# A change to a kernel

A Trainium2 kernel in Tile. Each change is traced through the code before it is run; then its result is given, and at the end why.

## The inputs

From the reference program:

~~~python
D_MODEL = 2048
BATCH = 1
SEQ = 256
DEPTH = 1
MIX_WIDTH = D_MODEL // 2
N_BRANCHES = 3
EPS = 1e-6
CHUNK = 128
GM_WIDTH = MIX_WIDTH
GM_GROUP_CH = 128
GM_GROUPS = GM_WIDTH // GM_GROUP_CH
S5_WIDTH = MIX_WIDTH
S5_GROUP_CH = 16
S5_GROUPS = S5_WIDTH // S5_GROUP_CH
S5_STATE = 64
DT_MIN = 1e-3
DT_MAX = 1e-1
SB_WIDTH = MIX_WIDTH
SB_HEAD_DIM = 128
SB_HEADS = SB_WIDTH // SB_HEAD_DIM
SB_BLOCK = 128
PROJ_COLS = 2 * GM_WIDTH + S5_WIDTH + 3 * SB_WIDTH + N_BRANCHES * D_MODEL
D_FF = 4 * D_MODEL
kernel_name = "hybrid_gated_gmlp_s5_stickbreak"
~~~

The reference program's inputs, by name, type and shape:

~~~text
x: float32 [1, 256, 2048]
norm1_g: float32 [1, 2048]
w_in: float32 [1, 2048, 12288]
b_gate: float32 [1, 3, 2048]
gm_norm_g: float32 [1, 1024]
gm_w_s: float32 [1, 8, 128, 128]
gm_b_s: float32 [1, 8, 128]
s5_lambda_re: float32 [1, 64, 64]
s5_lambda_im: float32 [1, 64, 64]
s5_log_dt: float32 [1, 64]
s5_b_re: float32 [1, 64, 64, 16]
s5_b_im: float32 [1, 64, 64, 16]
s5_c_re: float32 [1, 64, 16, 64]
s5_c_im: float32 [1, 64, 16, 64]
s5_d: float32 [1, 1024]
s5_w_glu: float32 [1, 1024, 1024]
s5_b_glu: float32 [1, 1024]
w_branch: float32 [1, 3, 1024, 2048]
w_out: float32 [1, 2048, 2048]
norm2_g: float32 [1, 2048]
w_mlp_in: float32 [1, 2048, 8192]
w_mlp_out: float32 [1, 8192, 2048]
final_g: float32 [2048]
~~~

## The kernel

This version passes the check below.

~~~python
import math
from contextlib import ExitStack
import numpy as np
import concourse.bass as bass
import concourse.tile as tile
from concourse import mybir
from concourse._compat import with_exitstack
F32 = mybir.dt.float32
F32R = mybir.dt.float32r
I32 = mybir.dt.int32
AF = mybir.ActivationFunctionType
ALU = mybir.AluOpType
AX = mybir.AxisListType
P = 128
D = 2048
T = 256
NT = T // P
KT = D // P
MIX = 1024
MT = MIX // P
FF = 8192
NPAIR = 32
EPS = 1e-6
NACT = 32
NWARM = 6
NWARM2 = 3
NRAW = 4
MANUAL = [getattr(mybir.EngineType, n) for n in ("PE", "DVE", "Activation", "SP")]
UNIT_NS = 2560.0
NCRED = 2
MAGIC = 12582912.0
C_G1, C_G2, C_BG, C_GM, C_D, C_GLU = 0, 16, 32, 80, 88, 96
NCOLS = 104
class Split:
    def __init__(self, ctx, nkt, name):
        self.ctx, self.name = ctx, name
        self.t = [None] * (nkt // 2)
    def pair(self, i):
        if self.t[i] is None:
            self.t[i] = self.ctx.a4([P, 2, 2, T], F32R, f"{self.name}{i}")
        return self.t[i]
    def hi(self, kt):
        return self.pair(kt // 2)[:, kt % 2, 0, :]
    def lo(self, kt):
        return self.pair(kt // 2)[:, kt % 2, 1, :]
class Ctx:
    pass
class Metered:
    def __init__(self, eng):
        self.eng, self.spent = eng, 0.0
    def __getattr__(self, name):
        fn = getattr(self.eng, name)
        def call(*a, **kw):
            o = kw.get("out", a[0] if a else None)
            n = 1
            for d in o.shape[1:]:
                n *= d
            if name == "tensor_reduce":
                n = 16
            fast = name in ("tensor_scalar", "memset", "tensor_copy")
            self.spent += (180 if n <= 128 else 65) + n * (0.52 if fast else 1.042)
            return fn(*a, **kw)
        return call
@with_exitstack
def hybrid_trunk(
    ctx: ExitStack,
    tc: tile.TileContext,
    x: bass.AP,
    w_in: bass.AP,
    w_br: bass.AP,
    w_out: bass.AP,
    w_glu: bass.AP,
    w_m1: bass.AP,
    w_m2: bass.AP,
    cols: bass.AP,
    final_g: bass.AP,
    gm_ws: bass.AP,
    gm_bs: bass.AP,
    s5_par: bass.AP,
    s5_b: bass.AP,
    s5_c: bass.AP,
    out: bass.AP,
):
    nc = tc.nc
    V, S, G, PE = Metered(nc.vector), nc.scalar, nc.gpsimd, nc.tensor
    ctx.enter_context(tc.manual_schedule(engines=set(MANUAL)))
    const = ctx.enter_context(tc.tile_pool(name="const", bufs=1))
    acts = ctx.enter_context(tc.tile_pool(name="acts", bufs=NACT))
    wraw = ctx.enter_context(tc.tile_pool(name="wraw", bufs=NRAW))
    whi = ctx.enter_context(tc.tile_pool(name="whi", bufs=4))
    wlo = ctx.enter_context(tc.tile_pool(name="wlo", bufs=4))
    s5w = ctx.enter_context(tc.tile_pool(name="s5w", bufs=2))
    dram = ctx.enter_context(tc.tile_pool(name="dram", bufs=1, space=bass.MemoryType.DRAM))
    ps_mm = ctx.enter_context(tc.tile_pool(name="ps_mm", bufs=4, space=bass.MemoryType.PSUM))
    ps_sd = ctx.enter_context(tc.tile_pool(name="ps_sd", bufs=4, space=bass.MemoryType.PSUM))
    env = Ctx()
    def a4(shape, dt, name):
        return acts.tile(shape, dt, tag="a4", name=name)
    env.a4 = a4
    def cst(shape, name, dt=F32):
        return const.tile(shape, dt, tag=name, name=name)
    def t2k(shape, name):
        return s5w.tile(shape, F32, tag="t2k", name=name)
    def side(name):
        return ps_sd.tile([P, 512], F32, tag="sd", name=name)
    units = []
    def add_units(src, g, k0, k1):
        r = []
        for ku in range(k0, k1):
            r.append(len(units))
            units.append(src[g, ku])
        return r
    plan = []
    for kind, i, g in (("s5", 0, 4), ("s5", 1, 5), ("q", 0, 6), ("k", 0, 8), ("v", 0, 10),
                       ("q", 1, 7), ("k", 1, 9), ("v", 1, 11),
                       ("vg", 0, 2), ("vg", 1, 3), ("u", 0, 0), ("u", 1, 1)):
        plan.append((kind, i, add_units(w_in, g, 0, 8)))
    for d in range(4):
        for n in (2, 0):
            plan.append((f"gate{n}", d, add_units(w_in, 12 + 4 * n + d, 0, 8)))
            plan.append((f"br{n}", d, add_units(w_br[n], d, 0, 4)))
    for d in range(4):
        plan.append(("gate1", d, add_units(w_in, 12 + 4 + d, 0, 8)))
    for i in range(2):
        plan.append(("glu", i, add_units(w_glu, i, 0, 4)))
    for d in range(4):
        plan.append(("br1", d, add_units(w_br[1], d, 0, 4)))
    for i in range(4):
        plan.append(("out", i, add_units(w_out, i, 0, 8)))
    for q in range(4):
        for i in range(4):
            plan.append(("m1", (q, i), add_units(w_m1, 4 * q + i, 0, 8)))
        for i in range(4):
            plan.append(("m2", (q, i), add_units(w_m2, i, 8 * q, 8 * q + 8)))
    raws, loaded = [], {}
    def dma_to(n, parts=1):
        while len(raws) <= min(n, len(units) - 1):
            u = len(raws)
            raw = wraw.tile([P, 2, 512], F32, tag="raw", name=f"raw{u}")
            w = 2 // parts
            for k in range(0, 2, w):
                nc.sync.dma_start(raw[:, k:k + w, :], units[u][:, k:k + w, :])
            raws.append(raw)
    nconv = [0]
    def conv_to(n, parts=1):
        while nconv[0] <= min(n, len(units) - 1):
            u = nconv[0]
            dma_to(u)
            raw = raws[u]
            raws[u] = None
            if u >= len(units) - 4:
                hi, lo = (a4([P, 2, 512], F32R, f"{n_}{u}") for n_ in ("hi", "lo"))
            else:
                hi = whi.tile([P, 2, 512], F32R, tag="hi", name=f"hi{u}")
                lo = wlo.tile([P, 2, 512], F32R, tag="lo", name=f"lo{u}")
            w = 2 // parts
            for j in range(parts):
                k = slice(j * w, j * w + w)
                S.copy(hi[:, k, :], raw[:, k, :])
                V.tensor_sub(lo[:, k, :], raw[:, k, :], hi[:, k, :].bitcast(F32))
            loaded[u] = (hi, lo)
            nconv[0] += 1
    BAR = "bar"
    tasks = []
    credit = [0.0]
    def pump():
        credit[0] = min(credit[0] + UNIT_NS - V.spent, NCRED * UNIT_NS)
        V.spent = 0.0
        for ent in list(tasks):
            while credit[0] > V.spent:
                try:
                    c = next(ent[1])
                except StopIteration:
                    tasks.remove(ent)
                    break
                if c == BAR:
                    break
    def drain(name):
        for ent in list(tasks):
            if ent[0] == name:
                for _ in ent[1]:
                    pass
                tasks.remove(ent)
    def spawn(name, gen, front=True):
        tasks.insert(0 if front else len(tasks), (name, gen))
    slot = [0]
    late = []
    def flush():
        due = [f for n, f in late if n <= slot[0]]
        late[:] = [e for e in late if e[0] > slot[0]]
        for f in due:
            f()
    def later(n, f):
        late.append((slot[0] + n, f))
    def begin_unit(u, lead):
        dma_to(u + 5)
        conv_to(u + lead)
        flush()
        return loaded.pop(u)
    def end_unit():
        pump()
        slot[0] += 1
    def run_T(us, src, evac, lead=3, mid=None, delay=1):
        ps = [ps_mm.tile([P, 2, T], F32, tag="mm", name=f"mm{us[0]}_{b}") for b in range(2)]
        nk = len(us)
        for i, u in enumerate(us):
            hi, lo = begin_unit(u, lead)
            for nb in range(4):
                po = ps[nb // 2][:, nb % 2, :]
                for k in range(2):
                    kt = 2 * i + k
                    wh = hi[:, k, nb * P:(nb + 1) * P]
                    PE.matmul(po, lhsT=wh, rhs=src.hi(kt), start=kt == 0 and nb % 2 == 0, stop=False)
                    PE.matmul(po, lhsT=wh, rhs=src.lo(kt), start=False, stop=False)
                if nb == 1 and mid is not None:
                    mid(i)
            for nb in range(4):
                po = ps[nb // 2][:, nb % 2, :]
                for k in range(2):
                    kt = 2 * i + k
                    PE.matmul(po, lhsT=lo[:, k, nb * P:(nb + 1) * P], rhs=src.hi(kt), start=False,
                              stop=kt == 2 * nk - 1 and nb % 2 == 1)
            if i == nk - 1:
                for b in range(2):
                    late.append((slot[0] + delay, lambda b=b: evac(b, ps[b])))
                flush()
            end_unit()
    def run_N(us, src, evac):
        ps = [ps_mm.tile([P, 512], F32, tag="mm", name=f"mm{us[0]}_{tt}") for tt in range(NT)]
        nk = len(us)
        for i, u in enumerate(us):
            hi, lo = begin_unit(u, 3)
            for part in range(2):
                for tt in range(NT):
                    for k in range(2):
                        kt = 2 * i + k
                        xh = src.hi(kt)[:, tt * P:(tt + 1) * P]
                        xl = src.lo(kt)[:, tt * P:(tt + 1) * P]
                        if part == 0:
                            PE.matmul(ps[tt], lhsT=xh, rhs=hi[:, k, :], start=kt == 0, stop=False)
                            PE.matmul(ps[tt], lhsT=xl, rhs=hi[:, k, :], start=False, stop=False)
                        else:
                            PE.matmul(ps[tt], lhsT=xh, rhs=lo[:, k, :], start=False,
                                      stop=kt == 2 * nk - 1)
            if i == nk - 1:
                for tt in range(NT):
                    late.append((slot[0] + 1, lambda tt=tt: evac(tt, ps[tt])))
            end_unit()
    def run_last(us, src, evac):
        w = []
        nk = len(us)
        for tt, c0, c1 in ((0, 0, 512), (1, 0, 256), (1, 256, 512)):
            ps = ps_mm.tile([P, 512], F32, tag="mm", name=f"mml{tt}_{c0}")
            po = ps[:, 0:c1 - c0]
            for kt in range(2 * nk):
                if kt % 2 == 0 and tt == 0:
                    w.append(begin_unit(us[kt // 2], 7))
                    slot[0] += 1
                hi, lo = (t[:, kt % 2, c0:c1] for t in w[kt // 2])
                xh = src.hi(kt)[:, tt * P:(tt + 1) * P]
                xl = src.lo(kt)[:, tt * P:(tt + 1) * P]
                PE.matmul(po, lhsT=xh, rhs=hi, start=kt == 0, stop=False)
                PE.matmul(po, lhsT=xh, rhs=lo, start=False, stop=False)
                PE.matmul(po, lhsT=xl, rhs=hi, start=False, stop=kt == 2 * nk - 1)
            evac(tt, c0, c1, po)
    def inv_rms(ss, n, name):
        w = ss.shape[1]
        s = cst([P, w], name + "_s")
        V.tensor_reduce(out=s, in_=ss, axis=AX.X, op=ALU.add)
        V.tensor_scalar(out=s, in0=s, scalar1=1.0 / n, scalar2=EPS, op0=ALU.mult, op1=ALU.add)
        r = cst([P, w], name + "_r")
        G.tensor_tensor(r, s, mhalf[:, 0:w], ALU.pow)
        return r
    def sumsq(src, acc, junk):
        S.activation(junk, src, AF.Square, accum_out=acc)
    def split1(dst, kt, src):
        S.copy(dst.hi(kt), src)
        V.tensor_sub(dst.lo(kt), src, dst.hi(kt).bitcast(F32))
    def split2(dst, i, src):
        t = dst.pair(i)
        S.copy(t[:, :, 0, :], src)
        V.tensor_sub(t[:, :, 1, :], src, t[:, :, 0, :].bitcast(F32))
    def transposes(chunk, half, name):
        pts = []
        for j in range(2):
            pt = side(f"{name}_{j}")
            for tt in range(NT):
                PE.transpose(pt[:, tt * P:(tt + 1) * P],
                             chunk[:, tt, (2 * half + j) * P:(2 * half + j + 1) * P], ident)
            pts.append(pt)
        return pts
    def split_scaled(pts, dst, kt0, gcol):
        for j, pt in enumerate(pts):
            kt = kt0 + j
            sc = colv[:, gcol + kt:gcol + kt + 1]
            S.activation(dst.hi(kt), pt[:, :T], AF.Copy, scale=sc)
            V.scalar_tensor_tensor(out=dst.lo(kt), in0=pt[:, :T], scalar=sc,
                                   in1=dst.hi(kt).bitcast(F32), op0=ALU.mult, op1=ALU.subtract)
    xt = [a4([P, NT, 512], F32, f"x{c}") for c in range(4)]
    def load_x(c, lo=0, hi=512):
        nc.sync.dma_start(xt[c][:, :, lo:hi],
                          x[:, c * 512 + lo:c * 512 + hi].rearrange("(a p) c -> p a c", p=P))
    load_x(0, 0, 256)
    dma_to(0, parts=2)
    load_x(0, 256, 512)
    dma_to(1)
    load_x(1)
    dma_to(2)
    load_x(2)
    dma_to(3)
    load_x(3)
    mhalf = cst([P, NT], "mhalf")
    V.memset(mhalf, -0.5)
    S.copy(cst([P, NT], "warm"), mhalf)
    colv = cst([P, NCOLS], "colv")
    S.dma_start(colv, cols)
    par = cst([P, 3, NPAIR], "par")
    S.dma_start(par, s5_par)
    ones = cst([P, P], "ones")
    G.memset(ones, 1.0)
    ident = cst([P, P], "ident")
    G.affine_select(out=ident, in_=ones, pattern=[[1, P]], compare_op=ALU.is_equal,
                    fill=0.0, base=0, channel_multiplier=-1)
    nones = cst([P, P], "nones")
    G.memset(nones, -1.0)
    ntri = cst([P, P], "ntri")
    G.affine_select(out=ntri, in_=nones, pattern=[[-1, P]], compare_op=ALU.is_gt,
                    fill=0.0, base=0, channel_multiplier=1)
    pw = side("pwarm")
    wz = cst([P, P], "wz")
    V.memset(wz, 0.0)
    def warm(n):
        for i in range(n):
            PE.matmul(pw[:, 0:P], lhsT=wz, rhs=wz, start=True, stop=True)
    warm(NWARM)
    xs = Split(env, KT, "xs")
    ss1 = cst([P, NT, 4], "ss1")
    ssv = cst([P, NT, 2], "ssv")
    ss2 = cst([P, NT, 4], "ss2")
    ss3 = cst([P, NT, 5], "ss3")
    V.memset(ss3, 0.0)
    rbc = cst([P, T], "rbc")
    r1 = []
    def x_half(i):
        c, half = divmod(i, 2)
        pt = transposes(xt[c], half, f"xt{i}")
        if i == 0:
            warm(NWARM2)
        split_scaled(pt, xs, 2 * i, C_G1)
    def norm1_sums():
        for c in range(4):
            for tt in range(NT):
                sumsq(xt[c][:, tt, :], ss1[:, tt, c:c + 1], xt[c][:, tt, :])
            yield BAR
        yield from norm1_rows()
    def norm1_rows():
        r1.append(inv_rms(ss1, D, "r1"))
        yield BAR
        diag = [t2k([P, P], f"diag{tt}") for tt in range(NT)]
        for tt in range(NT):
            V.tensor_scalar(out=diag[tt], in0=ident, scalar1=r1[0][:, tt:tt + 1], scalar2=None, op0=ALU.mult)
        yield BAR
        pr = side("prow")
        for tt in range(NT):
            PE.matmul(pr[:, tt * P:(tt + 1) * P], lhsT=ones, rhs=diag[tt], start=True, stop=True)
        yield BAR
        S.copy(rbc, pr[:, :T])
    s5x = [a4([P, 4, T], F32, f"s5x{i}") for i in range(2)]
    gs = Split(env, MT, "gs")
    ud = dram.tile([P, MT, 2, T], F32R, name="ud")
    bd = dram.tile([P, MT, 2, 2 * P], F32R, name="bd")
    st = {}
    def s5_split_b():
        for i in range(2):
            br = a4([P, 4, 2 * P], F32, f"br{i}")
            S.dma_start(br, s5_b[:, 4 * i:4 * i + 4])
            yield BAR
            yield BAR
            hi = a4([P, 4, 2 * P], F32R, f"bh{i}")
            lo = a4([P, 4, 2 * P], F32R, f"bl{i}")
            S.copy(hi, br)
            V.tensor_sub(lo, br, hi.bitcast(F32))
            yield 1135
            yield BAR
            G.dma_start(bd[:, 4 * i:4 * i + 4, 0, :], hi)
            G.dma_start(bd[:, 4 * i:4 * i + 4, 1, :], lo)
    def s5_split_u(i):
        hi = a4([P, 4, T], F32R, f"uh{i}")
        lo = a4([P, 4, T], F32R, f"ul{i}")
        S.copy(hi, s5x[i])
        V.tensor_sub(lo, s5x[i], hi.bitcast(F32))
        yield 1135
        yield BAR
        G.dma_start(ud[:, 4 * i:4 * i + 4, 0, :], hi)
        G.dma_start(ud[:, 4 * i:4 * i + 4, 1, :], lo)
    def dve_exp(dst, src, name):
        sh = list(src.shape)
        def tmp(n, dt=F32):
            return s5w.tile(sh, dt, tag="e" + n, name=f"{name}_{n}", bufs=1)
        xc, n, r, p, n1 = tmp("x"), tmp("n"), tmp("r"), tmp("p"), tmp("m")
        V.tensor_scalar(out=xc, in0=src, scalar1=-104.0, scalar2=89.0, op0=ALU.max, op1=ALU.min)
        V.tensor_scalar(out=n, in0=xc, scalar1=1.4426950408889634, scalar2=MAGIC, op0=ALU.mult, op1=ALU.add)
        V.tensor_scalar(out=n, in0=n, scalar1=-MAGIC, scalar2=None, op0=ALU.add)
        V.scalar_tensor_tensor(out=r, in0=n, scalar=-0.693359375, in1=xc, op0=ALU.mult, op1=ALU.add)
        V.scalar_tensor_tensor(out=r, in0=n, scalar=2.12194440e-4, in1=r, op0=ALU.mult, op1=ALU.add)
        yield 500
        V.tensor_scalar(out=p, in0=r, scalar1=1.0 / 5040, scalar2=None, op0=ALU.mult)
        for f in (720, 120, 24, 6, 2, 1):
            V.scalar_tensor_tensor(out=p, in0=p, scalar=1.0 / f, in1=r, op0=ALU.add, op1=ALU.mult)
        V.tensor_scalar(out=p, in0=p, scalar1=1.0, scalar2=None, op0=ALU.add)
        yield 800
        V.tensor_scalar(out=n1, in0=n, scalar1=0.5, scalar2=MAGIC, op0=ALU.mult, op1=ALU.add)
        V.tensor_scalar(out=n1, in0=n1, scalar1=-MAGIC, scalar2=None, op0=ALU.add)
        V.tensor_sub(n, n, n1)
        for i, m in enumerate((n1, n)):
            e = tmp(f"i{i}", I32)
            V.tensor_scalar(out=e, in0=m, scalar1=8388608.0, scalar2=127.0 * 8388608.0,
                            op0=ALU.mult, op1=ALU.add)
            V.tensor_mul(p if i == 0 else dst, p, e.bitcast(F32))
        yield 700
    def s5_prep():
        lre, lim, ldt = par[:, 0, :], par[:, 1, :], par[:, 2, :]
        sh = [P, NPAIR]
        def tl(n):
            return cst(sh, "s5_" + n)
        dt, mag, a, b = tl("dt"), tl("mag"), tl("a"), tl("b")
        yield from dve_exp(dt, ldt, "edt")
        V.tensor_mul(a, lre, dt)
        yield from dve_exp(mag, a, "emag")
        V.tensor_mul(a, lim, dt)
        V.tensor_scalar(out=b, in0=a, scalar1=0.15915494309189535, scalar2=MAGIC, op0=ALU.mult, op1=ALU.add)
        V.tensor_scalar(out=b, in0=b, scalar1=-MAGIC, scalar2=None, op0=ALU.add)
        for c in (-6.28125, -0.0019350051879882812, -3.019916050561733e-07):
            V.scalar_tensor_tensor(out=a, in0=b, scalar=c, in1=a, op0=ALU.mult, op1=ALU.add)
        V.tensor_scalar(out=a, in0=a, scalar1=-3.1415925, scalar2=3.1415925, op0=ALU.max, op1=ALU.min)
        cs = cst([P, 2, NPAIR], "s5_cs")
        sh_ = tl("shalf")
        yield 700
        yield BAR
        S.activation(cs[:, 1, :], a, AF.Sin)
        S.activation(sh_, a, AF.Sin, scale=0.5)
        yield BAR
        V.tensor_mul(sh_, sh_, sh_)
        V.tensor_scalar(out=cs[:, 0, :], in0=sh_, scalar1=-2.0, scalar2=1.0, op0=ALU.mult, op1=ALU.add)
        nre, nim, den = tl("nre"), tl("nim"), tl("den")
        V.tensor_mul(nre, mag, cs[:, 0, :])
        V.tensor_scalar(out=nre, in0=nre, scalar1=-1.0, scalar2=None, op0=ALU.add)
        V.tensor_mul(nim, mag, cs[:, 1, :])
        V.tensor_mul(den, lre, lre)
        V.tensor_mul(a, lim, lim)
        V.tensor_add(den, den, a)
        V.reciprocal(den, den)
        yield 1000
        kre, kim = tl("kre"), tl("kim")
        V.tensor_mul(kre, nre, lre)
        V.tensor_mul(a, nim, lim)
        V.tensor_add(kre, kre, a)
        V.tensor_mul(kre, kre, den)
        V.tensor_mul(kim, nim, lre)
        V.tensor_mul(a, nre, lim)
        V.tensor_sub(kim, kim, a)
        V.tensor_mul(kim, kim, den)
        yield 800
        e1 = a4([P, 2, NPAIR, 16], F32, "e1")
        e16 = a4([P, 2, NPAIR, 8], F32, "e16")
        t1 = s5w.tile([P, 2, NPAIR, 8], F32, tag="T1", name="et1", bufs=1)
        t2 = s5w.tile([P, 2, NPAIR, 8], F32, tag="T2", name="et2", bufs=1)
        def unit_len():
            V.tensor_mul(t1[:, :, :, 0], cs, cs)
            V.tensor_add(a, t1[:, 0, :, 0], t1[:, 1, :, 0])
            V.tensor_scalar(out=a, in0=a, scalar1=-0.5, scalar2=1.5, op0=ALU.mult, op1=ALU.add)
            V.tensor_mul(cs, cs, a[:, None, :].to_broadcast([P, 2, NPAIR]))
        unit_len()
        for e, ms in ((e1, (1, 2, 4, 8)), (e16, (1, 2, 4))):
            V.memset(e[:, 0, :, 0:1], 1.0)
            V.memset(e[:, 1, :, 0:1], 0.0)
            for m in ms:
                bc = [P, 2, NPAIR, m]
                v1, v2, e0 = t1[:, :, :, 0:m], t2[:, :, :, 0:m], e[:, :, :, 0:m]
                V.tensor_mul(v1, e0, cs[:, 0:1, :, None].to_broadcast(bc))
                V.tensor_mul(v2, e0, cs[:, 1:2, :, None].to_broadcast(bc))
                V.tensor_sub(e[:, 0, :, m:2 * m], v1[:, 0], v2[:, 1])
                V.tensor_add(e[:, 1, :, m:2 * m], v1[:, 1], v2[:, 0])
                yield 300 + 100 * m
                b2 = [P, 2, NPAIR]
                u1, u2 = t1[:, :, :, 0], t2[:, :, :, 0]
                V.tensor_mul(u1, cs, cs[:, 0:1, :].to_broadcast(b2))
                V.tensor_mul(u2, cs, cs[:, 1:2, :].to_broadcast(b2))
                V.tensor_sub(cs[:, 0, :], u1[:, 0], u2[:, 1])
                V.tensor_add(cs[:, 1, :], u1[:, 1], u2[:, 0])
                unit_len()
                yield 900
        st.update(mag=mag, kre=kre, kim=kim, e1=e1, e16=e16, e128=cs)
    def s5_run():
        mag, kre, kim, e1, e16, e128 = (st[n] for n in ("mag", "kre", "kim", "e1", "e16", "e128"))
        bu_of, cks, cts, st_of, bs_of, tab, py, pbs, tmp = {}, {}, {}, {}, {}, {}, {}, {}, {}
        bdv = bd.rearrange("(i p) h s c -> p h s i c", p=32)
        udv = ud.rearrange("(i p) h s c -> p h s i c", p=32)
        def stack(ch):
            h, c = divmod(ch, 2)
            bs = s5w.tile([P, 2, 2 * P], F32R, tag="bs", name=f"bs{ch}")
            su = s5w.tile([P, 2, T], F32R, tag="su", name=f"su{ch}")
            for blk in range(3):
                rows = slice(32 * blk, 32 * blk + 32)
                G.dma_start(bs[rows], bdv[:, h, blk % 2, 2 * c:2 * c + 2])
                G.dma_start(su[rows], udv[:, h, blk // 2, 2 * c:2 * c + 2])
            bs_of[ch], st_of[ch] = bs, su
            if c == 1:
                ct = s5w.tile([P, 2, 4, 32], F32, tag="ct", name=f"ct{h}", bufs=1)
                S.dma_start(ct, s5_c[:, h])
                cts[h] = ct
        def bu_mm(ch):
            su, bs = st_of.pop(ch), bs_of.pop(ch)
            pbs[ch] = []
            for j in range(2):
                pb = side(f"pb{ch}_{j}")
                for ri in range(2):
                    PE.matmul(pb[:, ri * T:(ri + 1) * T], lhsT=bs[0:96, j, ri * P:(ri + 1) * P],
                              rhs=su[0:96, j, :], start=True, stop=True)
                pbs[ch].append(pb)
        def bu_evac(ch):
            bu = a4([P, 2, 2, T], F32, f"bu{ch}")
            for j, pb in enumerate(pbs.pop(ch)):
                S.copy(bu[:, :, j, :], pb.rearrange("p (r t) -> p r t", r=2))
            bu_of[ch] = bu
        def make_ck(h):
            ct = cts.pop(h)
            ck = s5w.tile([P, 2, 4, 32], F32, tag="ck", name=f"ck{h}")
            u1 = s5w.tile([P, 2, 4, 32], F32, tag="T1", name=f"cu1_{h}", bufs=1)
            u2 = s5w.tile([P, 2, 4, 32], F32, tag="T2", name=f"cu2_{h}", bufs=1)
            js = slice(4 * h, 4 * h + 4)
            bc = [P, 2, 4, 32]
            V.tensor_mul(u1, ct, kre[:, None, js, None].to_broadcast(bc))
            V.tensor_mul(u2, ct, kim[:, None, js, None].to_broadcast(bc))
            V.tensor_sub(ck[:, 0], u1[:, 0], u2[:, 1])
            f = "p j c -> p (j c)"
            V.scalar_tensor_tensor(out=ck[:, 1].rearrange(f), in0=u1[:, 1].rearrange(f), scalar=-1.0,
                                   in1=u2[:, 0].rearrange(f), op0=ALU.mult, op1=ALU.subtract)
            cks[h] = ck
        def table_a(ch):
            j0 = 2 * ch
            cs = tab[ch] = a4([P, 2, 2, T], F32, f"cs{ch}")
            t1 = s5w.tile([P, 2, 2, P], F32, tag="T1", name=f"tt1_{ch}", bufs=1)
            t2 = s5w.tile([P, 2, 2, P], F32, tag="T2", name=f"tt2_{ch}", bufs=1)
            bc = [P, 2, 8, 16]
            def hi_(ri):
                return e16[:, ri, j0:j0 + 2, :, None].to_broadcast(bc)
            def lo_(ri):
                return e1[:, ri, j0:j0 + 2, None, :].to_broadcast(bc)
            def v4(t, ri):
                return t[:, ri].rearrange("p j (a b) -> p j a b", a=8)
            for ri in range(2):
                V.tensor_mul(v4(t1, ri), hi_(0), lo_(ri))
                V.tensor_mul(v4(t2, ri), hi_(1), lo_(ri))
                yield 670
            V.tensor_sub(cs[:, 0, :, 0:P], t1[:, 0], t2[:, 1])
            V.tensor_add(cs[:, 1, :, 0:P], t1[:, 1], t2[:, 0])
            yield 670
        def table_b(ch):
            cs = tab[ch]
            m = tmp[ch] = t2k([P, 2, 2, P], f"td{ch}")
            for j in range(2):
                jj = 2 * ch + j
                for ri in range(2):
                    S.activation(m[:, ri, j, :], cs[:, 1, j, 0:P], AF.Copy, scale=e128[:, 1 - ri, jj:jj + 1])
        def table_c(ch):
            cs, m = tab[ch], tmp.pop(ch)
            for j in range(2):
                jj = 2 * ch + j
                for ri in range(2):
                    V.scalar_tensor_tensor(out=cs[:, ri, j, P:T], in0=cs[:, 0, j, 0:P],
                                           scalar=e128[:, ri, jj:jj + 1], in1=m[:, ri, j, :],
                                           op0=ALU.mult, op1=ALU.add if ri else ALU.subtract)
                yield 400
        def rotate(cs, z, sign):
            t1 = s5w.tile([P, 2, 2, T], F32, tag="T1", name="rt1", bufs=1)
            t2 = s5w.tile([P, 2, 2, T], F32, tag="T2", name="rt2", bufs=1)
            f1 = "p r j t -> p r (j t)"
            bc = [P, 2, 2 * T]
            csf = cs.rearrange(f1)
            zf = z.rearrange(f1)
            V.tensor_mul(t1.rearrange(f1), zf, csf[:, 0:1, :].to_broadcast(bc))
            yield 1135
            V.tensor_mul(t2.rearrange(f1), zf, csf[:, 1:2, :].to_broadcast(bc))
            yield 1135
            if sign > 0:
                V.tensor_sub(z[:, 0], t1[:, 0], t2[:, 1])
                yield 600
                V.tensor_add(z[:, 1], t1[:, 1], t2[:, 0])
                yield 600
            else:
                V.tensor_add(z[:, 0], t1[:, 0], t2[:, 1])
                yield 600
                V.tensor_sub(z[:, 1], t1[:, 1], t2[:, 0])
                yield 600
        def y_mm(h):
            py[h] = side(f"py{h}")
            s = [bu_of.pop(2 * h + c) for c in range(2)]
            for ri in range(2):
                for i in range(4):
                    PE.matmul(py[h][32 * i:32 * i + 32, :T], lhsT=cks[h][:, ri, i, :],
                              rhs=s[i // 2][:, ri, i % 2, :], start=ri == 0, stop=ri == 1,
                              tile_position=(0, 32 * i))
        def y_evac(h):
            y = s5x[h // 4][:, h % 4, :]
            V.scalar_tensor_tensor(out=y, in0=y, scalar=colv[:, C_D + h:C_D + h + 1],
                                   in1=py.pop(h)[:, :T], op0=ALU.mult, op1=ALU.add)
            S.activation(y, y, AF.Gelu_apprx_tanh)
            yield 0
        stack(0)
        yield from table_a(0)
        yield BAR
        stack(1)
        table_b(0)
        yield BAR
        bu_mm(0)
        yield from table_c(0)
        yield BAR
        bu_evac(0)
        for ch in range(16):
            yield BAR
            if ch + 2 < 16:
                stack(ch + 2)
            if ch + 1 < 16:
                bu_mm(ch + 1)
            if ch > 0 and ch % 2 == 0:
                y_mm(ch // 2 - 1)
            yield BAR
            if ch + 1 < 16:
                bu_evac(ch + 1)
            if ch > 0 and ch % 2 == 0:
                yield from y_evac(ch // 2 - 1)
            yield from rotate(tab[ch], bu_of[ch], -1)
            if ch + 1 < 16:
                yield from table_a(ch + 1)
            for j in range(2):
                jj = 2 * ch + j
                for ri in range(2):
                    z = bu_of[ch][:, ri, j, :]
                    V.tensor_tensor_scan(out=z, data0=mag[:, jj:jj + 1].to_broadcast([P, T]), data1=z,
                                         initial=0.0, op0=ALU.mult, op1=ALU.add)
                yield 700
            if ch + 1 < 16:
                table_b(ch + 1)
            yield from rotate(tab.pop(ch), bu_of[ch], 1)
            if ch % 2 == 0:
                make_ck(ch // 2)
                yield 1200
            if ch + 1 < 16:
                yield from table_c(ch + 1)
        yield BAR
        yield BAR
        y_mm(7)
        yield BAR
        yield from y_evac(7)
        yield BAR
        for i in range(4):
            split2(gs, i, s5x[i // 2][:, 2 * (i % 2):2 * (i % 2) + 2, :])
            yield 0
    qT, kT, vN = [None, None], [None, None], [None, None]
    yc = Split(env, MT, "yc")
    def attention(half):
        scale = 1.0 / math.sqrt(P)
        fl = "p e b t -> p (e b t)"
        for hb in (2 * half, 2 * half + 1):
            hs = (2 * hb, 2 * hb + 1)
            pz = []
            for h in hs:
                q, k = qT[h // 4][:, h % 4, :], kT[h // 4][:, h % 4, :]
                p = side(f"pz{h}")
                PE.matmul(p[:, 0:T], lhsT=k[:, 0:P], rhs=q, start=True, stop=True)
                PE.matmul(p[:, T:T + P], lhsT=k[:, P:T], rhs=q[:, P:T], start=True, stop=True)
                pz.append(p)
            yield BAR
            za = a4([P, 2, 3, P], F32, f"za{hb}")
            le = a4([P, 2, 3, P], F32, f"le{hb}")
            for e in range(2):
                S.activation(za[:, e].rearrange("p b t -> p (b t)"), pz[e][:, 0:T + P], AF.Copy, scale=scale)
                G.affine_select(out=za[:, e, 0:3:2, :], in_=za[:, e, 0:3:2, :], pattern=[[0, 2], [1, P]],
                                compare_op=ALU.is_gt, fill=-1e30, base=0, channel_multiplier=-1)
            yield BAR
            sp = a4([P, 2, 3, P], F32, f"sp{hb}")
            zf, lf, sf = za.rearrange(fl), le.rearrange(fl), sp.rearrange(fl)
            S.activation(lf, zf, AF.Abs)
            S.activation(lf, lf, AF.Exp, scale=-1.0)
            S.activation(lf, lf, AF.Ln, bias=1.0)
            yield BAR
            yield BAR
            V.scalar_tensor_tensor(out=sf, in0=zf, scalar=0.0, in1=lf, op0=ALU.max, op1=ALU.add)
            V.scalar_tensor_tensor(out=zf, in0=zf, scalar=0.0, in1=lf, op0=ALU.min, op1=ALU.subtract)
            yield 1700
            yield BAR
            pcs = []
            for e, h in enumerate(hs):
                pc = side(f"pc{h}")
                PE.matmul(pc[:, 0:T], lhsT=ntri, rhs=sp[:, e, 0:2, :].rearrange("p b t -> p (b t)"),
                          start=True, stop=False)
                PE.matmul(pc[:, P:T], lhsT=nones, rhs=sp[:, e, 2, :], start=False, stop=True)
                PE.matmul(pc[:, T:T + P], lhsT=ntri, rhs=sp[:, e, 2, :], start=True, stop=True)
                pcs.append(pc)
            yield BAR
            for e in range(2):
                V.tensor_add(le[:, e].rearrange("p b t -> p (b t)"), pcs[e][:, 0:T + P],
                             za[:, e].rearrange("p b t -> p (b t)"))
            S.activation(lf, lf, AF.Exp)
            yield 1000
            yield BAR
            v = vN[hb // 2]
            pys = []
            for e, h in enumerate(hs):
                p = side(f"pyc{h}")
                c0 = (h % 4) * P
                PE.matmul(p[:, 0:T], lhsT=v[:, 0, c0:c0 + P],
                          rhs=le[:, e, 0:2, :].rearrange("p b t -> p (b t)"), start=True, stop=False)
                PE.matmul(p[:, P:T], lhsT=v[:, 1, c0:c0 + P], rhs=le[:, e, 2, :], start=False, stop=True)
                pys.append(p)
            yield BAR
            for e, h in enumerate(hs):
                split1(yc, h, pys[e][:, 0:T])
            yield 700
    uT, vg = [None, None], [None, None]
    ya = Split(env, MT, "ya")
    gm = {}
    def gmlp_load():
        ws = a4([P, MT, P], F32, "ws")
        S.dma_start(ws, gm_ws)
        bs = a4([P, MT, P], F32, "bs")
        S.dma_start(bs, gm_bs.partition_broadcast(P))
        gm.update(ws=ws, bs=bs)
    def gmlp():
        ws, bs = gm["ws"], gm["bs"]
        G.affine_select(out=ws, in_=ws, pattern=[[0, MT], [1, P]], compare_op=ALU.is_ge, fill=0.0,
                        base=0, channel_multiplier=-1)
        rv = inv_rms(ssv, MIX, "rv")
        yield 200
        yield BAR
        for g in range(2):
            for tt in range(NT):
                V.tensor_scalar(out=vg[g][:, tt, :], in0=vg[g][:, tt, :], scalar1=rv[:, tt:tt + 1],
                                scalar2=None, op0=ALU.mult)
            yield 700
        yield BAR
        while "u" not in gm:
            yield BAR
        for i in range(MT // 2):
            pm = side(f"pm{i}")
            pv = pm.rearrange("p (g c t) -> p g c t", g=2, c=NT)
            for e in range(2):
                g = 2 * i + e
                c0 = (g % 4) * P
                for c in range(NT):
                    PE.matmul(pv[:, e, c, :], lhsT=vg[g // 4][:, c, c0:c0 + P], rhs=ws[:, g, :],
                              start=True, stop=True)
            yield BAR
            m = t2k([P, 2, T], f"gmix{i}")
            for e in range(2):
                g = 2 * i + e
                V.scalar_tensor_tensor(out=m[:, e, :].rearrange("p (c t) -> p c t", c=NT), in0=pv[:, e],
                                       scalar=colv[:, C_GM + g:C_GM + g + 1],
                                       in1=bs[:, g:g + 1, :].to_broadcast([P, NT, P]),
                                       op0=ALU.mult, op1=ALU.add)
            g = 2 * i
            V.tensor_mul(m, m, uT[g // 4][:, g % 4:g % 4 + 2, :])
            yield 1300
            split2(ya, i, m)
            yield 600
    merged, gate, x2, st2, ffs, fg = {}, {}, [], {}, {}, []
    yb = Split(env, MT, "yb")
    ms = Split(env, KT, "ms")
    xs2 = Split(env, KT, "xz")
    def finish(tt):
        r = inv_rms(ss3[:, tt:tt + 1, :], D, f"r3_{tt}")
        for c in range(4):
            v = x2[c][:, tt, :]
            if c != 1:
                V.tensor_scalar(out=v, in0=v, scalar1=r, scalar2=None, op0=ALU.mult)
            else:
                S.activation(v, v, AF.Copy, scale=r)
            nc.sync.dma_start(out[tt * P:(tt + 1) * P, c * 512:(c + 1) * 512], v)
    b2t = [P, 2, T]
    rb = rbc[:, None, :].to_broadcast(b2t)
    def do_proj(kind, i, us):
        dsts = {"s5": s5x, "q": qT, "k": kT, "u": uT}[kind]
        def ev(b, ps):
            if dsts[i] is None:
                dsts[i] = a4([P, 4, T], F32, f"{kind}{i}")
            dst = dsts[i]
            o = dst[:, 2 * b:2 * b + 2, :]
            V.tensor_mul(o, ps, rb)
            if kind == "u":
                def act():
                    S.activation(o, o, AF.Gelu_apprx_tanh)
                    if i == 1 and b == 1:
                        gm["u"] = True
                later(1, act)
            if kind == "s5" and b == 1:
                spawn(f"su{i}", s5_split_u(i))
                if i == 1:
                    spawn("s5", s5_go(), front=False)
        run_T(us, xs, ev)
    def s5_go():
        while any(n in ("s5p", "s5b", "su0", "su1") for n, _ in tasks):
            yield BAR
        for _ in range(3):
            yield BAR
        yield from s5_run()
    def do_nat(kind, i, us):
        dsts = vN if kind == "v" else vg
        def ev(tt, ps):
            if tt == 0:
                dsts[i] = a4([P, NT, 512], F32, f"{kind}{i}")
            dst = dsts[i]
            S.activation(dst[:, tt, :], ps, AF.Gelu_apprx_tanh if kind == "vg" else AF.Copy,
                         scale=r1[0][:, tt:tt + 1])
            if kind == "vg":
                sumsq(dst[:, tt, :], ssv[:, tt, i:i + 1], ps)
            if kind == "v" and tt == 1:
                spawn(f"att{i}", attention(i))
            if kind == "vg" and i == 1 and tt == 1:
                spawn("gmlp", gmlp())
        if kind == "vg" and i == 1:
            gmlp_load()
        run_N(us, xs, ev)
    def do_gate(n, d, us):
        def ev(b, ps):
            if b == 0:
                gate[n, d] = a4([P, 4, T], F32, f"gate{n}_{d}")
            gt = gate[n, d]
            V.tensor_mul(gt[:, 2 * b:2 * b + 2, :], ps, rb)
            def act():
                for nb in (2 * b, 2 * b + 1):
                    c = C_BG + 16 * n + 4 * d + nb
                    S.activation(gt[:, nb, :], gt[:, nb, :], AF.Sigmoid, bias=colv[:, c:c + 1])
            later(1 + b, act)
        run_T(us, xs, ev)
    def do_branch(n, d, us):
        if n != 1:
            drain({2: "att1", 0: "gmlp"}[n])
        def ev(b, ps):
            gt = gate[n, d]
            if n == 2:
                merged[d] = gt
            g = gt[:, 2 * b:2 * b + 2, :]
            m = merged[d][:, 2 * b:2 * b + 2, :]
            V.tensor_mul(g, g, ps)
            if n != 2:
                V.tensor_add(m, m, g)
            if n == 1:
                split2(ms, 2 * d + b, m)
        run_T(us, {2: yc, 0: ya, 1: yb}[n], ev)
    def do_glu(i, us):
        if i == 0:
            drain("s5")
        def ev(b, ps):
            t = t2k([P, 2, T], f"glu{i}_{b}")
            for e in range(2):
                c = C_GLU + 4 * i + 2 * b + e
                S.activation(t[:, e, :], ps[:, e, :], AF.Sigmoid, bias=colv[:, c:c + 1])
            V.tensor_mul(t, t, s5x[i][:, 2 * b:2 * b + 2, :])
            split2(yb, 2 * i + b, t)
        run_T(us, gs, ev, delay=0)
    def do_out(c, us):
        t = a4([P, NT, 512], F32, f"x2_{c}")
        S.dma_start(t, x[:, c * 512:(c + 1) * 512].rearrange("(a p) c -> p a c", p=P))
        x2.append(t)
        def ev(tt, ps):
            V.tensor_add(t[:, tt, :], t[:, tt, :], ps)
            sumsq(t[:, tt, :], ss2[:, tt, c:c + 1], ps)
            if tt == 1:
                spawn(f"tr{c}", tr())
                if c == 3:
                    spawn("r2", rr(), front=False)
        def tr():
            for half in range(2):
                yield BAR
                pts = transposes(t, half, f"zt{c}_{half}")
                yield BAR
                split_scaled(pts, xs2, 4 * c + 2 * half, C_G2)
                yield 800
        def rr():
            r2 = inv_rms(ss2, D, "r2")
            rsq = st2["rsq"] = cst([P, NT], "rsq")
            yield BAR
            V.tensor_mul(rsq, r2, r2)
        run_N(us, ms, ev)
    def do_m1(q, i, us):
        if i == 0:
            ffs[q] = Split(env, 16, f"ff{q}_")
        def ev(b, ps):
            t = t2k([P, 2, T], f"relu{q}_{i}_{b}")
            S.activation(t, ps, AF.Relu)
            def square():
                V.tensor_mul(t, t, t)
                split2(ffs[q], 2 * i + b, t)
            later(1, square)
        run_T(us, xs2, ev)
    def do_m2(q, c, us):
        if q == 3 and c == 0:
            for j in range(2):
                f = a4([P, 2, 512], F32, f"fg{j}")
                S.dma_start(f, final_g[j * 1024:(j + 1) * 1024].rearrange("(a c) -> a c", a=2)
                            .partition_broadcast(P))
                fg.extend((f[:, 0, :], f[:, 1, :]))
        def ev_at(tt, c0, c1, ps):
            v = x2[c][:, tt, c0:c1]
            V.scalar_tensor_tensor(out=v, in0=ps, scalar=st2["rsq"][:, tt:tt + 1], in1=v,
                                   op0=ALU.mult, op1=ALU.add)
            if q == 3:
                part = c + (c0 > 0)
                sumsq(v, ss3[:, tt, part:part + 1], ps)
                V.tensor_mul(v, v, fg[c][:, c0:c1])
                if c == 3 and c1 == 512:
                    finish(tt)
        if (q, c) == (3, 3):
            run_last(us, ffs[q], ev_at)
        else:
            run_N(us, ffs[q], lambda tt, ps: ev_at(tt, 0, 512, ps))
    for kind, arg, us in plan:
        if kind == "s5" and arg == 0:
            x_half(0)
            conv_to(0, parts=2)
            def ev0(b, ps):
                V.tensor_mul(s5x[0][:, 2 * b:2 * b + 2, :], ps, rb)
                if b == 1:
                    spawn("su0", s5_split_u(0))
            def mid0(i):
                if i == 0:
                    x_half(1)
                elif i in (1, 3, 5):
                    x_half(i + 1)
                    conv_to(i + 1)
                    x_half(i + 2)
                conv_to(max(i + 1, {4: 6, 5: 7, 6: 8, 7: 10}.get(i, 0)))
                if i == 6:
                    spawn("rows", norm1_sums())
                if i == 7:
                    spawn("s5p", s5_prep(), front=False)
                    spawn("s5b", s5_split_b(), front=False)
            run_T(us, xs, ev0, lead=0, mid=mid0, delay=8)
        elif kind in ("s5", "q", "k", "u"):
            do_proj(kind, arg, us)
        elif kind in ("v", "vg"):
            do_nat(kind, arg, us)
        elif kind.startswith("gate"):
            do_gate(int(kind[4]), arg, us)
        elif kind.startswith("br"):
            do_branch(int(kind[2]), arg, us)
        elif kind == "glu":
            do_glu(arg, us)
        elif kind == "out":
            do_out(arg, us)
        elif kind == "m1":
            do_m1(*arg, us)
        else:
            do_m2(*arg, us)
def _tiles(w):
    k, n = w.shape
    return np.ascontiguousarray(w.reshape(k // 256, 2, P, n // 512, 512).transpose(3, 0, 2, 1, 4))
def _cols(v):
    return v.reshape(-1, P).T
def _layout(x, norm1_g, w_in, b_gate, gm_norm_g, gm_w_s, gm_b_s, s5_lambda_re, s5_lambda_im, s5_log_dt,
            s5_b_re, s5_b_im, s5_c_re, s5_c_im, s5_d, s5_w_glu, s5_b_glu, w_branch, w_out, norm2_g,
            w_mlp_in, w_mlp_out, final_g):
    a = {}
    a["x"] = x.reshape(T, D)
    a["w_in"] = _tiles(w_in[0])
    a["w_br"] = np.stack([_tiles(w_branch[0, n]) for n in range(3)])
    a["w_out"] = _tiles(w_out[0])
    a["w_glu"] = _tiles(s5_w_glu[0])
    a["w_m1"] = _tiles(w_mlp_in[0])
    a["w_m2"] = _tiles(w_mlp_out[0])
    a["cols"] = np.concatenate([_cols(norm1_g[0]), _cols(norm2_g[0]), _cols(b_gate[0]), _cols(gm_norm_g[0]),
                                _cols(s5_d[0]), _cols(s5_b_glu[0])], axis=1)
    a["final_g"] = final_g
    a["gm_ws"] = gm_w_s[0].transpose(2, 0, 1)
    a["gm_bs"] = gm_b_s[0]
    def states(v):
        return v.reshape(NPAIR, P).T
    par = np.empty((P, 3, NPAIR), np.float32)
    par[:, 0] = states(s5_lambda_re[0])
    par[:, 1] = states(s5_lambda_im[0])
    par[:, 2] = states(np.broadcast_to(s5_log_dt[0][:, None], (64, 64)))
    a["s5_par"] = par
    b = np.zeros((4, 2, 16, 8, 2, 2, 64), np.float32)
    c = np.zeros((2, 64, 8, 2, 4, 2, 16), np.float32)
    for ri, (bb, cc) in enumerate(((s5_b_re, s5_c_re), (s5_b_im, s5_c_im))):
        bb = bb[0].reshape(8, 4, 2, 64, 16)
        cc = cc[0].reshape(8, 4, 2, 16, 64)
        for r in range(2):
            b[:, r, :, :, ri, r, :] = bb[:, :, r].transpose(1, 3, 0, 2)
            c[r, :, :, ri, :, r, :] = cc[:, :, r].transpose(3, 0, 1, 2)
    a["s5_b"] = b.reshape(P, 8, 2 * P)
    a["s5_c"] = c.reshape(P, 8, 2, 4, 32)
    return {n: np.ascontiguousarray(v) for n, v in a.items()}
def kernel(**inputs):
    import concourse.bacc as _bacc
    from concourse.bass_utils import run_bass_kernel_spmd as _run
    nc = _bacc.Bacc("TRN2", target_bir_lowering=False, num_devices=1)
    arrays = {f"in_{n}": v for n, v in _layout(**{n: np.asarray(v) for n, v in inputs.items()}).items()}
    args = {n[3:]: nc.dram_tensor(n, v.shape, mybir.dt.from_np(v.dtype), kind="ExternalInput").ap()
            for n, v in arrays.items()}
    args["out"] = nc.dram_tensor("out_0", (T, D), F32, kind="ExternalOutput").ap()
    with tile.TileContext(nc) as tc:
        hybrid_trunk(tc, **args)
    r = _run(nc, [arrays], core_ids=[0])
    return r.results[0]["out_0"].reshape(1, T, D)
~~~

## The check

Each version is built for the chip and then run in the instruction-level simulator with its race detector on. The run must end, and the outputs must be finite and agree with the reference within bounds. A version can fail by a data race, a semaphore race, a deadlock, NaN or inf, wrong values, a read of memory that it has not written, or a refusal by the build. The simulator fills memory that was never written with NaN and refuses most reads of bytes that still belong to an earlier tile. Tile gives a tile its slot at its first write; tiles of one tag take their slots in the order in which the code first writes them, while other ready work may be reordered; a deadlock over slots is found when the kernel is built.

## Change 1, to the kernel above

~~~diff
--- before.py
+++ after.py
@@ -43,6 +43,8 @@
         return self.pair(kt // 2)[:, kt % 2, 0, :]
     def lo(self, kt):
         return self.pair(kt // 2)[:, kt % 2, 1, :]
+    def both(self, kt):
+        return self.pair(kt // 2)[:, kt % 2].rearrange("p h t -> p (h t)")
 class Ctx:
     pass
 class Metered:
@@ -91,7 +93,7 @@
     wlo = ctx.enter_context(tc.tile_pool(name="wlo", bufs=4))
     s5w = ctx.enter_context(tc.tile_pool(name="s5w", bufs=2))
     dram = ctx.enter_context(tc.tile_pool(name="dram", bufs=1, space=bass.MemoryType.DRAM))
-    ps_mm = ctx.enter_context(tc.tile_pool(name="ps_mm", bufs=4, space=bass.MemoryType.PSUM))
+    ps_mm = ctx.enter_context(tc.tile_pool(name="ps_mm", bufs=2, space=bass.MemoryType.PSUM))
     ps_sd = ctx.enter_context(tc.tile_pool(name="ps_sd", bufs=4, space=bass.MemoryType.PSUM))
     env = Ctx()
     def a4(shape, dt, name):
@@ -128,8 +130,8 @@
     for i in range(4):
         plan.append(("out", i, add_units(w_out, i, 0, 8)))
     for q in range(4):
-        for i in range(4):
-            plan.append(("m1", (q, i), add_units(w_m1, 4 * q + i, 0, 8)))
+        for i in range(8):
+            plan.append(("m1", (q, i), add_units(w_m1, 8 * q + i, 0, 4)))
         for i in range(4):
             plan.append(("m2", (q, i), add_units(w_m2, i, 8 * q, 8 * q + 8)))
     raws, loaded = [], {}
@@ -200,8 +202,27 @@
     def end_unit():
         pump()
         slot[0] += 1
+    def two_banks(name):
+        return ps_mm.tile([P, 2, 512], F32, tag="mm", name=name)
+    def run_W(us, src, evac):
+        pt = two_banks(f"mm{us[0]}")
+        last = 4 * len(us) - 1
+        for i, u in enumerate(us):
+            hi, lo = (w.rearrange("p a (b c) -> p (a b) c", b=2) for w in begin_unit(u, 3))
+            for nb in range(2):
+                for k in range(4):
+                    PE.matmul(pt[:, nb, :], lhsT=hi[:, k, nb * P:(nb + 1) * P], rhs=src.both(4 * i + k),
+                              start=4 * i + k == 0, stop=False)
+            for nb in range(2):
+                for k in range(4):
+                    PE.matmul(pt[:, nb, T:], lhsT=lo[:, k, nb * P:(nb + 1) * P], rhs=src.hi(4 * i + k),
+                              start=False, stop=4 * i + k == last)
+            if i == len(us) - 1:
+                later(1, lambda: evac(pt))
+            end_unit()
     def run_T(us, src, evac, lead=3, mid=None, delay=1):
-        ps = [ps_mm.tile([P, 2, T], F32, tag="mm", name=f"mm{us[0]}_{b}") for b in range(2)]
+        pt = two_banks(f"mm{us[0]}")
+        ps = [pt[:, b, :].rearrange("p (e t) -> p e t", e=2) for b in range(2)]
         nk = len(us)
         for i, u in enumerate(us):
             hi, lo = begin_unit(u, lead)
@@ -226,7 +247,8 @@
                 flush()
             end_unit()
     def run_N(us, src, evac):
-        ps = [ps_mm.tile([P, 512], F32, tag="mm", name=f"mm{us[0]}_{tt}") for tt in range(NT)]
+        pt = two_banks(f"mm{us[0]}")
+        ps = [pt[:, tt, :] for tt in range(NT)]
         nk = len(us)
         for i, u in enumerate(us):
             hi, lo = begin_unit(u, 3)
@@ -250,8 +272,9 @@
         w = []
         nk = len(us)
         for tt, c0, c1 in ((0, 0, 512), (1, 0, 256), (1, 256, 512)):
-            ps = ps_mm.tile([P, 512], F32, tag="mm", name=f"mml{tt}_{c0}")
-            po = ps[:, 0:c1 - c0]
+            if c0 == 0:
+                pt = two_banks(f"mml{tt}")
+            po = pt[:, 1 if c0 else 0, 0:c1 - c0]
             for kt in range(2 * nk):
                 if kt % 2 == 0 and tt == 0:
                     w.append(begin_unit(us[kt // 2], 7))
@@ -886,14 +909,15 @@
     def do_m1(q, i, us):
         if i == 0:
             ffs[q] = Split(env, 16, f"ff{q}_")
-        def ev(b, ps):
-            t = t2k([P, 2, T], f"relu{q}_{i}_{b}")
-            S.activation(t, ps, AF.Relu)
+        def ev(ps):
+            t = t2k([P, 2, T], f"relu{q}_{i}")
+            S.copy(t, ps[:, :, T:])
+            V.tensor_add(t, ps[:, :, :T], t)
             def square():
-                V.tensor_mul(t, t, t)
-                split2(ffs[q], 2 * i + b, t)
+                V.scalar_tensor_tensor(out=t, in0=t, scalar=0.0, in1=t, op0=ALU.max, op1=ALU.mult)
+                split2(ffs[q], i, t)
             later(1, square)
-        run_T(us, xs2, ev)
+        run_W(us, xs2, ev)
     def do_m2(q, c, us):
         if q == 3 and c == 0:
             for j in range(2):
@@ -956,6 +980,10 @@
 def _tiles(w):
     k, n = w.shape
     return np.ascontiguousarray(w.reshape(k // 256, 2, P, n // 512, 512).transpose(3, 0, 2, 1, 4))
+def _tiles_T(w):
+    k, n = w.shape
+    t = np.ascontiguousarray(w.reshape(k // 512, 4, P, n // 256, 256).transpose(3, 0, 2, 1, 4))
+    return t.reshape(n // 256, k // 512, P, 2, 512)
 def _cols(v):
     return v.reshape(-1, P).T
 def _layout(x, norm1_g, w_in, b_gate, gm_norm_g, gm_w_s, gm_b_s, s5_lambda_re, s5_lambda_im, s5_log_dt,
@@ -967,7 +995,7 @@
     a["w_br"] = np.stack([_tiles(w_branch[0, n]) for n in range(3)])
     a["w_out"] = _tiles(w_out[0])
     a["w_glu"] = _tiles(s5_w_glu[0])
-    a["w_m1"] = _tiles(w_mlp_in[0])
+    a["w_m1"] = _tiles_T(w_mlp_in[0])
     a["w_m2"] = _tiles(w_mlp_out[0])
     a["cols"] = np.concatenate([_cols(norm1_g[0]), _cols(norm2_g[0]), _cols(b_gate[0]), _cols(gm_norm_g[0]),
                                 _cols(s5_d[0]), _cols(s5_b_glu[0])], axis=1)
~~~

### Trace

1. Hunks in order.
- `Split.both(kt)`: a [P, 512] view over hi then lo of one kt.
- `ps_mm`: bufs 4 to 2.
- Plan: 8 `m1` groups of 4 units per q, in place of 4 groups of 8.
- `two_banks`: [P, 2, 512] F32 tiles on tag "mm".
- `run_W`: new matmul loop for m1.
- `run_T`, `run_N`, `run_last`: their accumulators become views of two-bank tiles.
- `do_m1`: evacuation joins two halves; relu moves into the square.
- `_tiles_T` and `a["w_m1"]`: new host layout.

2. PSUM space. One "mm" tile is 2*512*4 = 4096 bytes per partition, two banks. Two slots take 4 banks, and `ps_sd` takes 4 one-bank slots. That is 8 banks, or 16 KiB, exactly the PSUM that the Trainium skill's PSUM page gives. The total equals the old one, 4 + 4.

3. Slot reuse of "mm". Does a later group need a slot whose evacuation has not been emitted? The tightest case is s5 0 with `delay=8`. Its last unit is slot 7, so its evac is due at slot 15 and is flushed in `begin_unit(15)`. s5 1 holds the second slot over units 8..15. q 0 first writes in unit 16, after both banks of s5 0 have been read. The s5 1 evac is flushed in `begin_unit(16)`. Other groups evacuate at the next group's first unit, before that group's matmuls, and a third group starts later still. No cycle appears.

4. `run_T` and `run_N` views. `pt[:, b, :].rearrange("p (e t) -> p e t", e=2)` is [P, 2, 256] in bank b. `start=kt == 0 and nb % 2 == 0` clears bank nb//2 once, as in separate tiles. For `run_N`, `pt[:, tt, :]` is one bank per tt with its own start. Both keep one first_mm per bank.

5. `run_last`. (0,0,512) takes a tile, bank 0. (1,0,256) takes a new tile, bank 0. (1,256,512) has `c0` nonzero, keeps that tile and uses bank 1. Its start cannot clear bits in bank 0, because a zero region is one bank.

6. Weight layout. `w_mlp_in` is 2048 x 8192. The reshape is (4, 4, 128, 32, 256), transposed to (32, 4, 128, 4, 256), then reshaped to (32, 4, 128, 2, 512). `run_W` undoes the last fold with "p a (b c) -> p (a b) c", giving [P, 4, 256]. Entry k of unit ku holds rows (4*ku+k)*128+p, matching `src.both(4 * i + k)`. Group `8 * q + i` holds columns 2048q + 256i + nb*128. The plan asks for ku 0..3, in bounds.

7. Accumulation in `run_W`. i=0, k=0 sets start once for nb=0 and once for nb=1, in different banks. The hi matmul has N = 512, one bank, writing [wh*xh | wh*xl]. The lo matmul adds wl*xh into `pt[:, nb, T:]`, whose bits the start already set. For i=3, k=3, 4*3+3 = 15 equals `last`, so stop comes on the last. The sum of the halves is the same three products as before.

8. `do_m1` evac. `S.copy(t, ps[:, :, T:])` reads PSUM; `V.tensor_add(t, ps[:, :, :T], t)` has one PSUM input, legal by the PSUM page. max(t,0)*t is relu squared. `split2(ffs[q], i, t)` writes pair i, i.e. kt 2i and 2i+1, covering 0..15 over i = 0..7; m2 reads those in the same order. Each t2k tile is used up in the next slot's `square`, so two buffers serve.

9. Moved reads: who writes `xs2` before `run_W` reads it? The only writer is `tr()`, through `split_scaled(pts, xs2, 4 * c + 2 * half, C_G2)`. For c = 0..2 the tasks start at least one out group before m1. The close case is c = 3, which writes kt 12, 13 (half 0) and kt 14, 15 (half 1).

10. Start of that task. `run_N` for out 3 appends its evac with `slot[0] + 1`; the flush comes in `begin_unit` of the first m1 unit. There `ev(1, ...)` calls `spawn("tr3", tr())`. It is a generator, so nothing of it runs until `pump()`, at the end of that unit. `pump` stops a task at each BAR (`if c == BAR: break`), so each unit passes at most one BAR.
- End of m1 unit 0: first `yield BAR`.
- End of unit 1: `transposes(t, 0, ...)`, then BAR.
- End of unit 2: `split_scaled` of kt 12, 13, `yield 800`, and at best the BAR opening half 1.
- End of unit 3: at best `transposes` for half 1, then BAR.
- End of unit 4: at best `split_scaled` of kt 14, 15.
Low credit could only delay these; no `drain` names "tr3".

11. Readers. Under the old `run_T`, kt 14 and 15 were read in unit 7, after the end of unit 4, with room to spare. Under `run_W`, unit i reads kt 4i..4i+3:
- unit 0 reads 0..3;
- unit 2 reads 8..11;
- unit 3 reads 12..15.
kt 12, 13 can be emitted at the end of unit 2, just in time. For kt 14, unit 3 calls `src.both(14)`, hence `pair(7)`. `self.t[7]` is still None, so `a4` makes a fresh tile there and the matmul reads it. Its writer is emitted at the end of unit 4 at the earliest, after group 0 has issued all its matmuls.

12. Can anything close this? Dependency tracking orders a read behind writes already traced; here no write of that tile exists yet, so the later split is merely a write after the read. Pair 7 was not made earlier: out groups touch `ms`, not `xs2`, and `tr2` reaches only pairs 4 and 5. `mid` is not passed to `run_W`, and `late` holds no tr work. The gap is in emission order, hence present on every schedule.

13. Weighing. PSUM space, slot order, layout and arithmetic close. The remaining fault is certain: the first m1 group's fourth unit reads `xz7`, an "a4" tile with no write before it. Those bytes either were never written or belong to an earlier tile of the 32 a4 slots. The likely first failure is a refused read of unwritten data, caught in the simulator or while tracing. NaN in the output would be only its consequence.

Verdict before the run: it reads memory that it has not written, or goes out of bounds (chance of passing: 4 in 100).

### Result

The version read memory that it had not written, or went out of bounds.

~~~text
RuntimeError: Attempt to read data for sbuf tensor xz7_9781 (id: 1232) accessed memory that's potentially conflicting with
  - s5x1_133 (line 100, id: 29)
~~~

## Trying a fix

Step 11 found this. `xz7_9781` is pair 7 of `xs2`, kt 14 and 15, read by `src.both(14)` in `run_W` unit 3 before `tr3` splits into it. `s5x1_133` is the earlier "a4" tile whose bytes it meets.

~~~diff
--- before.py
+++ after.py
@@ -210,4 +210,5 @@
         for i, u in enumerate(us):
             hi, lo = (w.rearrange("p a (b c) -> p (a b) c", b=2) for w in begin_unit(u, 3))
+            drain(f"tr{i}")
             for nb in range(2):
                 for k in range(4):
~~~

Task `tr{i}` writes kt 4i to 4i+3, exactly what `run_W` unit i reads, so the drain traces every writer first. `tr3` is spawned in unit 0 and finished before unit 3's matmuls. Its remaining half takes two of four "sd" tiles, after the first half's two have been split, so slots should hold. Missing names do nothing. The remaining risk is a fault hidden behind the early stop, mainly in the new PSUM views or the `do_m1` evacuation. Chance of passing: 88 in 100.

The patched version passed the check.

The pass confirms that tracing the writers before each unit's reads removes the refusal; the patched version was not run on a chip. `drain(f"tr{i}")` cures the fault, since unit i reads just the kt that `tr{i}` writes. What it gives up is the spreading of the last transposes and splits over later units. Fewer BARs in `tr()` could bring the second split to the end of unit 2, but only where the credit in `pump` allows it. The pass does not prove each new PSUM view alone.

## Why change 1 failed

The deciding rule comes from the code and the refusal: a read must follow, in emission order, the write that fills its tile. Before the change `run_T` read kt 14 and 15 only in unit 7, while the second split is emitted at the end of unit 4 at the earliest, so units 5 and 6 were slack. That the reader is the matmul of unit 3 is likely, since the refusal names only tiles; the passing run agrees with it.

A chip would be harmed: with no write emitted first, the matmul would take stale bytes and give wrong sums (not run).

The trace in hindsight. Steps 10 and 11 decided it, and the recount agrees with their units. Step 3 is false where it says "Other groups evacuate at the next group's first unit": the glu groups use `delay=0` and are flushed in their own last unit, and `run_last` calls `evac` directly. Its finding of no cycle is unaffected. The result settles the doubt of step 12 whether anything closes the gap, and that of step 13 whether the bytes belonged to an earlier tile. Step 13's "caught in the simulator or while tracing" left the place of detection open. The patched version's pass bears out the findings of step 13 on space, slots, layout and arithmetic, taken together.

To carry over. When a change makes a consumer loop read an operand tile in an earlier unit, recount the earliest unit at which a generator that passes at most one BAR per unit emits that tile's write, allow for low credit, and compare it with the unit that first reads the tile.
